# A change to a kernel

A Trainium2 kernel in Tile. Each change is traced through the code before it is run; then its result is given, and at the end why.

## The inputs

From the reference program:

~~~python
D_MODEL = 1024
BATCH = 1
SEQ = 1024
DEPTH = 2
N_MIXERS = 2
N_POOL_LAYERS = (DEPTH + 1) // 2
N_GDN_LAYERS = DEPTH // 2
PLE_DIM = 256
D_FF = 4 * D_MODEL
POOL_WINDOWS = (2, 4, 8, 16)
N_POOL_GROUPS = len(POOL_WINDOWS)
POOL_GROUP = D_MODEL // N_POOL_GROUPS
GDN_HEADS = 8
GDN_HEAD_DIM = 128
GDN_KEY_DIM = GDN_HEADS * GDN_HEAD_DIM
GDN_VAL_DIM = GDN_HEADS * GDN_HEAD_DIM
GDN_CONV_DIM = 2 * GDN_KEY_DIM + GDN_VAL_DIM
GDN_IN_DIM = GDN_CONV_DIM + GDN_VAL_DIM + 2 * GDN_HEADS
CONV_WIDTH = 4
CHUNK = 64
DEEPNORM_ALPHA = (2.0 * DEPTH) ** 0.25
DEEPNORM_BETA = (8.0 * DEPTH) ** -0.25
LN_EPS = 1e-5
RMS_EPS = 1e-6
L2_EPS = 1e-6
kernel_name = "pool_gdn_deepnorm_hybrid"
_drawn_inputs = setup_inputs
def setup_inputs(seed: int = 0) -> dict:
    key = jax.random.key(seed)
    ks = jax.random.split(key, 20)
    f32 = jnp.float32
    nrm = lambda k, s: jax.random.normal(k, s, f32)
    dt = jnp.exp(jax.random.uniform(ks[9], (N_GDN_LAYERS, GDN_HEADS), f32,
                                    math.log(1e-3), math.log(1e-1)))
    return {
        "x": nrm(ks[0], (BATCH, SEQ, D_MODEL)),
        "p": nrm(ks[1], (DEPTH, BATCH, SEQ, PLE_DIM)),
        "ln_gain": 1.0 + 0.02 * nrm(ks[2], (DEPTH, 2, D_MODEL)),
        "ln_bias": 0.02 * nrm(ks[3], (DEPTH, 2, D_MODEL)),
        "pool_w": nrm(ks[4], (N_POOL_LAYERS, N_POOL_GROUPS, POOL_GROUP, POOL_GROUP)) * (POOL_GROUP ** -0.5) * DEEPNORM_BETA,
        "pool_b": 0.02 * nrm(ks[5], (N_POOL_LAYERS, N_POOL_GROUPS, POOL_GROUP)),
        "pool_scale": 1.0 + 0.1 * nrm(ks[6], (N_POOL_LAYERS, D_MODEL)),
        "gdn_w_in": nrm(ks[7], (N_GDN_LAYERS, D_MODEL, GDN_IN_DIM)) * (D_MODEL ** -0.5),
        "gdn_conv": nrm(ks[8], (N_GDN_LAYERS, CONV_WIDTH, GDN_CONV_DIM)) * (CONV_WIDTH ** -0.5),
        "gdn_a_log": jnp.log(jax.random.uniform(ks[10], (N_GDN_LAYERS, GDN_HEADS), f32, 1.0, 16.0)),
        "gdn_dt_bias": dt + jnp.log(-jnp.expm1(-dt)),
        "gdn_norm_w": 1.0 + 0.02 * nrm(ks[11], (N_GDN_LAYERS, GDN_HEAD_DIM)),
        "gdn_w_out": nrm(ks[12], (N_GDN_LAYERS, GDN_VAL_DIM, D_MODEL)) * (GDN_VAL_DIM ** -0.5) * DEEPNORM_BETA,
        "mlp_w1": nrm(ks[13], (DEPTH, D_MODEL, D_FF)) * (D_MODEL ** -0.5),
        "mlp_w2": nrm(ks[14], (DEPTH, D_FF, D_MODEL)) * (D_FF ** -0.5) * DEEPNORM_BETA,
        "ple_gate_w": nrm(ks[15], (DEPTH, D_MODEL, D_MODEL)) * (D_MODEL ** -0.5),
        "ple_gate_b": 0.02 * nrm(ks[16], (DEPTH, D_MODEL)),
        "ple_proj": nrm(ks[17], (DEPTH, PLE_DIM, D_MODEL)) * (PLE_DIM ** -0.5),
    }
def setup_inputs(seed=0):
    import zlib
    import numpy as np
    out = dict(_drawn_inputs(seed))
    spreads = {}
    factors = {'pool_b': 3.969, 'gdn_a_log': 2.749, 'gdn_norm_w': 8.0, 'ple_gate_b': 8.0}
    for name, (base, spread) in spreads.items():
        noise = np.random.default_rng([zlib.crc32(name.encode()), seed]).standard_normal(out[name].shape)
        drawn = base * np.exp(spread * noise) if base else spread * noise
        out[name] = __import__('jax').numpy.asarray(drawn.astype(out[name].dtype))
    for name, factor in factors.items():
        out[name] = (out[name] * factor).astype(out[name].dtype)
    return out
~~~

## The kernel

This version passes the check below. Parts that the changes do not touch are left out, as marked.

~~~python
from contextlib import ExitStack
import concourse.bass as bass
import concourse.tile as tile
from concourse import mybir
from concourse._compat import with_exitstack
F32 = mybir.dt.float32
F32R = mybir.dt.float32r
BF16 = mybir.dt.bfloat16
I32 = mybir.dt.int32
AF = mybir.ActivationFunctionType
ALU = mybir.AluOpType
AX = mybir.AxisListType
P = 128
S = 1024
D = 1024
H = 8
WINDOWS = (2, 4, 8, 16)
# ... lines 18 to 26 left out
def trunk(ctx: ExitStack, tc: tile.TileContext, io: dict):
    nc = tc.nc
    V, A, G, T = nc.vector, nc.scalar, nc.gpsimd, nc.tensor
    const = ctx.enter_context(tc.tile_pool(name="const", bufs=1))
    big = ctx.enter_context(tc.tile_pool(name="big", bufs=10))
    wsm = ctx.enter_context(tc.tile_pool(name="wsm", bufs=2))
    rawp = ctx.enter_context(tc.tile_pool(name="rawp", bufs=3))
    tmp = ctx.enter_context(tc.tile_pool(name="tmp", bufs=6))
    psum = ctx.enter_context(tc.tile_pool(name="psum", bufs=8, space=bass.MemoryType.PSUM))
    dram = ctx.enter_context(tc.tile_pool(name="dram", bufs=1, space=bass.MemoryType.DRAM))
    uid = [0]
    def nm(s):
        uid[0] += 1
        return f"{s}_{uid[0]}"
    def new_big(dt, s):
        return big.tile([P, 4096], dt, tag="big", name=nm(s))
    def new_ps():
        return psum.tile([P, 512], F32, tag="ps", name=nm("ps"))
    def new_tmp(dt=F32, s="tmp"):
        return tmp.tile([P, 512], dt, tag="tmp", name=nm(s))
    def new_raw():
        return rawp.tile([P, 1024], F32, tag="raw", name=nm("raw"))
    h4 = lambda ap: ap.rearrange("p (h c) -> p h c", h=4)
    ps4 = lambda: h4(new_ps())
    def split(hi, lo, src):
        A.copy(hi, src)
        V.tensor_tensor(lo, src, hi.bitcast(F32), ALU.subtract)
    def mm3(ps, lh, ll, rh, rl, first, last, more=False):
        T.matmul(ps, lh, rh, start=first, stop=False, skip_group_check=more)
        T.matmul(ps, lh, rl, start=False, stop=False, skip_group_check=more)
        T.matmul(ps, ll, rh, start=False, stop=last, skip_group_check=more)
    def load_wsm(src, pool=None):
        raw = new_raw()
        nc.sync.dma_start(raw, src)
        wh, wl = ((pool or wsm).tile([P, 8, P], F32R, tag="raw" if pool else s, name=nm(s)) for s in ("wh", "wl"))
        split(wh, wl, raw.rearrange("p (k c) -> p k c", k=8))
        return wh, wl
    def load_ba():
        raw = new_raw().rearrange("p (k c) -> p k c", k=8)
# ... lines 66 to 78 left out
        for _ in range(3):
# ... lines 80 to 82 left out
    def new_stats():
        st = const.tile([P, 8, 16], F32, tag="lnsm", name=nm("lnsm"), bufs=2)
# ... lines 85 to 89 left out
        A.activation(junk, y, AF.Square, bias=nmu, accum_out=ss)
# ... lines 91 to 100 left out
        for _ in range(1 if root else 3):
# ... lines 102 to 110 left out
    def transpose_split(y, x, t):
        xh, xl, o = x[0][t // 4], x[1][t // 4], (t % 4) * P
# ... lines 113 to 131 left out
    def fetch_w(src, nh, kk):
        raw = new_raw().rearrange("p (k c) -> p k c", k=2)
# ... lines 134 to 139 left out
        for kk in range(4):
# ... lines 141 to 143 left out
    def gate_logits(x, wk, gb, t, nh):
        xh, xl, o = x[0][t // 4], x[1][t // 4], (t % 4) * P
# ... lines 146 to 153 left out
        ps = new_ps()
# ... lines 155 to 159 left out
    def embed0():
        pT, ple = (new_big(F32R, s).rearrange("p (z k c) -> p z k c", z=2, k=2) for s in ("pT", "ple"))
        def load(dst, src, c):
            raw = new_raw().rearrange("p (k c) -> p k c", k=2)
            nc.sync.dma_start(raw, src[:, c].rearrange("(k p) c -> p k c", p=P))
            split(dst[:, 0, :, c], dst[:, 1, :, c], raw)
# ... lines 166 to 170 left out
    def embed1(pool):
        w, nxt = {}, {}
        def load_w(nh):
            w[nh] = [pool.tile([P, 2, 512], F32R, tag=s, name=nm(s)) for s in ("plh", "pll")]
            raw = new_raw().rearrange("p (k c) -> p k c", k=2)
            nc.sync.dma_start(raw, io["ple"][1][:, cols(nh)].rearrange("(k p) c -> p k c", p=P))
            split(*w[nh], raw)
        def load_p(t, nh):
            raw = new_tmp(F32, "praw").rearrange("p (z k c) -> p z k c", z=2, k=2)
# ... lines 180 to 199 left out
    def gate(i, x, acc, wk, gb, early, pending):
        xh, xl = x
        done = dict(early)
# ... lines 203 to 214 left out
        two = lambda t: t.rearrange("p (k c) -> p k c", k=2)
        sub = lambda o, a, b: V.tensor_tensor(o, a, b, ALU.subtract)
        add = lambda o, a, b: V.tensor_tensor(o, a, b, ALU.add)
        ra, rb = {}, {}
        def new_t():
            t = new_big(F32R, "xt").rearrange("p (z k c) -> p z k c", z=2, k=4)
            return t[:, 0], t[:, 1]
        def cut(t, r):
            for e in range(2):
                split(t[0][:, 2 * e:2 * e + 2, :], t[1][:, 2 * e:2 * e + 2, :], r[e])
        def make_t1():
            for e in range(2):
                r = ra[e] = two(wsm.tile([P, 1024], F32, tag="wh", name=nm("ra")))
# ... lines 228 to 231 left out
        def make_t2():
            for e in range(2):
                r = rb[e] = two(wsm.tile([P, 1024], F32, tag="wl", name=nm("rb")))
                sub(r, f(b22h, e), ra[e])
                add(r, r, f(b22l, e))
            cut(t2, rb)
        def make_t3():
            for e in range(2):
                r = ra[e] = two(wsm.tile([P, 1024], F32, tag="wh", name=nm("ra")))
                sub(r, rb[e], f(b11h, e))
                sub(r, r, f(b11l, e))
        def make_t4():
            for e in range(2):
                sub(rb[e], f(b21h, e), rb[e])
                add(rb[e], rb[e], f(b21l, e))
        t1, t2 = new_t(), new_t()
        make_t1()
        between = {4: make_t2, 5: make_t3, 6: make_t4}
        for t in (4, 5, 6, 7, 0, 1, 2, 3):
            s = gate_logits(x, wk, gb, t, 1)
            gate_apply(i, acc, s, t, 1)
            if t in between:
                between[t]()
            if t == 0:
                t4 = b12h, b12l
# ... lines 257 to 263 stand in the diff
        add = lambda o, a, b: V.tensor_tensor(o, a, b, ALU.add)
        with tc.tile_pool(name=f"mlp{i}", bufs=5) as q:
            new_h = lambda s: q.tile([P, 2, 512], F32, tag="q", name=nm(s))
            place = {P5: 0, P1: 1, P2: 2, P4: 3, P6: 4, P7: 5, P3: 6}
            st = {}
            n_op = [0]
            def prep_a(p, k):
                if p not in st:
                    w = []
                    for f in range(2):
                        r = new_raw()
                        nc.sync.dma_start(r, io["w1"][i, 2 * p + f])
                        r = r.rearrange("p (k c) -> p k c", k=8)
                        w += [r[:, 0:4, :], r[:, 4:8, :]]
                    st[p] = dict(w=w, op={}, ps={}, h={})
                d = st[p]
                a11, a12, a21, a22 = d["w"]
                if k == P1:
                    src = a11
                elif k == P2:
                    src = a12
                elif k == P6:
                    add(a21, a21, a22)
                    sub(a11, a21, a11)
                    src = a11
                elif k == P5:
                    src = a21
                elif k == P7:
                    src = new_tmp(F32, "s3").rearrange("p (k c) -> p k c", k=4)
                    sub(src, a22, a11)
                elif k == P4:
                    src = a22
                else:
                    sub(a12, a12, a11)
                    src = a12
                o = wsm.tile([P, 2, 4, P], F32R, tag=("wl", "wh")[n_op[0] % 2], name=nm("wo"))
# ... lines 300 to 302 left out
            def multiply_a(p, k):
                d = st[p]
                o, ps, h = d["op"].pop(k), d["ps"], d["h"]
                bank = {P1: 0, P6: 0, P7: 0, P4: 0, P2: 1, P5: 2, P3: 2}[k]
                new = k in (P1, P2, P5)
# ... lines 308 to 334 left out
                elif k == P3:
# ... lines 336 to 338 left out
                    s2, s3, s4 = d23[:, 0], d23[:, 1], d4[:, 0]
# ... lines 340 to 351 left out
            def load_w2(n):
# ... lines 353 to 355 left out
                src = io["w2"][i].rearrange("(g f p) c -> f p g c", f=2, p=P)
# ... lines 357 to 405 left out
            chain = {}
            where = {P1: (0, 0, 0), P2: (0, 0, 1), P5: (1, 1, 0), P6: (0, 1, 0), P7: (1, 1, 1), P4: (1, 0, 1), P3: (0, 1, 1)}
            def take(k, tt):
                th, nh, last = where[k]
# ... lines 410 to 415 left out
            bank = {P1: 0, P6: 0, P7: 0, P4: 0, P2: 1, P5: 2, P3: 2}
            def multiply_b(k, gs, tt):
                new = k in (P1, P2, P5)
# ... lines 419 to 421 left out
                for g in gs:
                    lh, ll, rh, rl = ops[k, g]
                    for j in range(2):
                        mm3(chain[bank[k], tt], lh[:, j, o], ll[:, j, o], rh[:, j, :], rl[j],
                            new and g == 0 and j == 0, g == 7 and j == 1, not new)
                if gs[-1] == 7:
                    take(k, tt)
            def norm(t):
                layer_norm(acc(t), stats(t), g2, b2, True, None if out is None else out[t * P:(t + 1) * P, :])
            seq = [(k, g) for k in (P1, P5, P6, P7, P4, P2, P3) for g in range(8)]
            order = []
            for p in range(17):
                order += [(p, P1), (p - 1, P4), (p, P2), (p - 1, P3), (p, P6), (p, P5), (p, P7)]
            order = [o for o in order if 0 <= o[0] < 16]
            for n in range(3):
                prep_a(*order[n])
            cut_t3()
            for n, o in enumerate(order):
                if n + 3 < len(order):
                    prep_a(*order[n + 3])
                if n == len(order) - 2:
                    for c in range(4):
# ... lines 444 to 449 stand in the diff
                if (k, g) == (P2, 0):
                    gb = new_big(F32, "gb")
                    g2, b2 = gb[:, 0:D], gb[:, D:2 * D]
                    nc.sync.dma_start(g2, io["rows"][row].partition_broadcast(P))
# ... lines 454 to 459 stand in the diff
                    finish(g)
                if k == P3 and g0 <= g < 7:
                    continue
                last = (k, g) == (P3, 7)
                for tt in range(4):
                    if last and ahead and tt in (0, 3):
                        for f in ahead[tt]:
                            f()
                    multiply_b(k, range(g0, 8) if last else (g,), tt)
                    if last:
                        norm(4 + tt)
        return [lambda t=t: finish(t) for t in range(4, 8)]
    x2_d = dram.tile([S, D], F32, name="x2_d")
    sz_d = dram.tile([H, P, S], F32, name="sz_d")
# ... lines 474 to 479 stand in the diff
    h_d = [[dram.tile([7, P, 2, 512], F32, name=f"h{i}_{g}_d", tag=f"h{i}_{g}_d") for g in range(8)] for i in range(2)]
    xd_d = dram.tile([2, H, 8, 64, 64], F32, name="xd_d")
    identr = const.tile([P, P], F32R, name="identr")
    ident = identr.bitcast(F32)
    def layer0(pool):
        pload, pp = embed0()
        for f in pload[0:2]:
            f()
        stage = new_big(F32, "stage")
        praw = stage[:, 0:2048].rearrange("p (g k c) -> p g k c", g=4, k=2)
        for g in range(2):
            nc.sync.dma_start(praw[:, 2 * g:2 * g + 2], io["pool_w"][2 * g:2 * g + 2].rearrange("g (k p) c -> p g k c", p=P))
        psc = load_bc(pool, ROW_POOL_S)
        nxt = load_wsm(io["xTt"][0])
        braw = stage[:, 2048:3584]
        nc.sync.dma_start(braw, io["band"].rearrange("p a c -> p (a c)"))
        craw = stage[:, 3584:3840].rearrange("p (a c) -> p a c", a=2)
        nc.sync.dma_start(craw, io["cmats"][:, 0:7:6, :])
        pbr = pool.tile([P, D], F32, tag="bc", name="pbr")
        G.memset(pbr, 0.0)
        nc.sync.dma_start(pbr[0:1, :], io["rows"][ROW_POOL_B:ROW_POOL_B + 1, :])
        nc.sync.dma_start(pbr[32:33, :], io["rows"][ROW_POOL_B:ROW_POOL_B + 1, :])
# ... lines 502 to 515 left out
        acc = new_acc()
# ... lines 517 to 524 left out
        for step in range(11):
            if step == 1:
                g1, b1 = load_bc(pool, 0), load_bc(pool, 4)
# ... lines 528 to 549 left out
            if t < 8:
                xh, xl = nxt
# ... lines 552 to 572 left out
            if step == 3:
                wk = new_wk()
                load_w_half(wk, io["gate"][0], 0)
                gb = load_bc(pool, ROW_GATE_B)
            t = step - 3
            if 0 <= t < 8:
                if t % 4 == 0:
                    for z, s in zip(x1, ("xh", "xl")):
                        z.append(new_big(F32R, s).rearrange("p (k c) -> p k c", k=8))
                transpose_split(acc(t), x1, t)
            t = step - 5
            if 0 <= t < 4:
                early.append((t, gate_logits(x1, wk, gb, t, 0)))
        return *gate(0, x1, acc, wk, gb, early, []), acc
    with tc.tile_pool(name="l0", bufs=4) as pool:
        r1, cut_t3, acc = layer0(pool)
    x2 = new_xT()
    def finish(t, acc=acc):
        nc.sync.dma_start(x2_d[t * P:(t + 1) * P, :], acc(t))
        transpose_split(acc(t), x2, t)
    first = {}
    def load_first(key, pool):
# ... lines 595 to 608 stand in the diff
        cr = pool.tile([P, 5, P], F32R, name="cr")
        V.tensor_copy(cr, raw)
        um, lm, ones, _, fold = (cr[:, a].bitcast(F32) for a in range(5))
        lmr = cr[:, 1]
        cw = pool.tile([P, 24, 4], F32, name="cw")
        nc.sync.dma_start(cw, io["conv"])
        nw = pool.tile([P, 1], F32, name="nw")
        nc.sync.dma_start(nw, io["norm_w"])
        hr = pool.tile([P, 2, 64], F32, name="hr")
        nc.sync.dma_start(hr, io["hrow"].partition_broadcast(P))
        halo = pool.tile([P, 24, 3], F32, name="halo")
        ba = pool.tile([P, S], F32, tag="u", name="ba")
        for s in ("beta", "ea", "g", "gl", "kn", "rk", "rt", "qn"):
            g[s] = sm(pool, s)
        for s in ("vs", "ca", "rs", "rs2"):
            g[s] = sm(gd, s)
        ghr = sm(pool, "gh", F32R)
        esuf = ex[:, 1, :]
        v3 = lambda t: t.rearrange("p (n h) -> p n h", n=8)
        def gates():
            pst = new_ps().rearrange("p (n c) -> p n c", n=8)
# ... lines 630 to 639 left out
            V.tensor_scalar(s1, e, 2.0, None, ALU.add)
# ... lines 641 to 644 left out
            for c in (15, 13, 11, 9, 7, 5, 3):
                V.scalar_tensor_tensor(q, q, 1.0 / c, s2, ALU.add, ALU.mult)
            V.scalar_tensor_tensor(q, q, 1.0, s1, ALU.add, ALU.mult)
            V.tensor_scalar(z, z, 0.0, None, ALU.max)
            V.scalar_tensor_tensor(z, q, 2.0, z, ALU.mult, ALU.add)
            V.scalar_tensor_tensor(g["g"], ea, -1.0, z, ALU.mult, ALU.mult)
            V.tensor_copy(ghr, g["g"])
            V.tensor_tensor(g["gl"], g["g"], ghr.bitcast(F32), ALU.subtract)
            V.tensor_scalar(beta, beta, 1.0, None, ALU.add)
            V.reciprocal(beta, beta)
        def sums():
            psx = new_ps()[:, 0:192].rearrange("p (a c) -> p a c", a=3)
# ... lines 657 to 662 stand in the diff
            rh, rl = new_tmp(F32R, "dh"), new_tmp(F32R, "dl")
            c = n * 8 + gi * 4
            m4 = um.unsqueeze(1).broadcast_to([P, 4, P])
            V.tensor_tensor(h4(rh), m4, bc4(ghr.bitcast(F32)[:, c:c + 4]), ALU.mult)
            V.tensor_tensor(h4(rl), m4, bc4(g["gl"][:, c:c + 4]), ALU.mult)
            masked[gi, n] = rh, rl
        def decay(gi, n):
            rh, rl = masked.pop((gi, n))
            ps = new_ps()
            T.matmul(ps, lmr, rh, start=True, stop=False)
            T.matmul(ps, lmr, rl, start=False, stop=True)
            e = new_tmp(F32, "e")
            A.activation(e, ps, AF.Exp)
            G.affine_select(h4(dec[gi][:, n, :]), h4(e), [[0, 4], [1, P]], base=0, channel_multiplier=-1,
                            compare_op=ALU.is_ge, fill=0.0)
            nc.sync.dma_start(dt_d[n, gi], dec[gi][:, n, :])
        def norm2(tiles, out, h, half):
            ps = ps4()
            for j in range(4):
                T.transpose(ps[:, j, :], chunk(tiles, half * 4 + j, h), ident)
            s = h4(new_tmp())
            if out is g["kn"]:
                A.activation(s, ps, AF.Square)
                kt = h4(new_tmp(F32, "kt"))
                A.copy(kt, ps)
                nc.sync.dma_start(kt_d[half * 4:half * 4 + 4, :, h, :].rearrange("n p c -> p n c"), kt)
                V.tensor_reduce(v3(out)[:, half * 4:half * 4 + 4, h], s, AX.X, ALU.add)
                return
            for j in range(4):
                c = (half * 4 + j) * 8 + h
                A.activation(s[:, j, :], ps[:, j, :], AF.Square, accum_out=out[:, c:c + 1])
# ... lines 694 to 702 left out
        def couple(h, half):
            ps = ps4()
            at = h4(new_tmp(F32, "at"))
# ... lines 706 to 717 left out
            nc.sync.dma_start(a21_d[h, ns].rearrange("n i j -> i n j"), at[0:64, :, 64:128])
        lanes = {}
        def lanes_load():
            L = new_big(F32, "L").rearrange("p (i j) -> p i j", i=64)
            nc.sync.dma_start(L, ad_d.rearrange("b h n i j -> (b h n) i j"))
            lanes["L"] = L
        def substitute(m):
            L = lanes["L"]
            u = pool.tile([P, 1024], F32, tag="u", name=nm("u"))
            w = 63 - m
            parts, o = [], 0
            for a, b in ((0, m // 2), (m // 2, m)):
                if b > a:
                    n = (b - a) * w
                    parts.append((a, b, u[:, o:o + n].rearrange("p (i j) -> p i j", j=w)))
                    o += n
            for a, b, v in parts:
                shape = [P, b - a, w]
                V.tensor_tensor(v, L[:, a:b, m:m + 1].broadcast_to(shape), L[:, m:m + 1, m + 1:64].broadcast_to(shape), ALU.mult)
            for a, b, v in parts:
                V.tensor_tensor(L[:, a:b, m + 1:64], L[:, a:b, m + 1:64], v, ALU.add)
        def lanes_store():
# ... lines 740 to 751 stand in the diff
            rsqrt(rs, qn, g["rt"])
# ... lines 753 to 765 stand in the diff
                G.memset(xin[:, 0:3], 0.0)
            A.copy(xin[:, 3:515], ps)
            A.activation(y, ps, AF.Copy, scale=cw[:, j, 3:4])
            if not hf:
# ... lines 770 to 776 stand in the diff
            A.activation(sg, sg, AF.Copy, scale=nw[:, 0:1])
# ... lines 778 to 787 stand in the diff
        for u, f in zip((0, 1, 1, 2), left):
            at(u, f)
        at(3, gates)
        at(5, sums)
        todo = [(gi, n) for gi in range(2) for n in range(8)]
        for k, (gi, n) in enumerate(todo):
# ... lines 794 to 800 stand in the diff
            at(u, scales, h0, h1)
# ... lines 802 to 826 stand in the diff
        fin = None
        for u, (s, h, hf) in enumerate(units):
            wh, wl = weights(u)
            weights(u + 1)
            ps = new_ps()
            for k in range(8):
                if s == "ba":
                    T.matmul(ps, wh[k // 4][:, k % 4, :], xh[hf][:, k, :], start=k == 0, stop=False)
                    T.matmul(ps, wh[k // 4][:, k % 4, :], xl[hf][:, k, :], start=False, stop=k == 7)
                else:
                    mm3(ps, wh[:, k, :], wl[:, k, :], xh[hf][:, k, :], xl[hf][:, k, :], k == 0, k == 7)
            fin = None
            if s == "ba":
                A.copy(ba[:, cols(hf)], ps)
            elif s == "z":
                z_out(h, hf, ps)
            else:
                fin = conv_a(s, h, jof[s] + h, hf, ps)
            for f in side.get(u, []):
# ... lines 846 to 860 stand in the diff
                szt = wsm.tile([P, 8, P], F32, tag="wl", name=nm("szt"))
            else:
                first = new_big(F32, "first").rearrange("p (a h c) -> p a h c", a=4, h=8)
                X, szt = first[:, 0], first[:, 1]
            G.memset(X[64:128, :, 0:64], 0.0)
            nc.sync.dma_start(X[0:64, :, 0:64], xd_d[0, :, n].rearrange("h i j -> i h j"))
            nc.sync.dma_start(X[64:128, :, 64:128], xd_d[1, :, n].rearrange("h i j -> i h j"))
# ... lines 868 to 874 stand in the diff
            ctr = new_big(F32, "ctr").rearrange("p (a h c) -> p a h c", a=8, h=4)
            if n < 7:
                nc.sync.dma_start(ctr[:, 0:2].rearrange("p a h c -> p (a h c)"), kt_d[n].rearrange("p h c -> p (h c)"))
            pre[n] = dict(X=X, szt=szt, t11=t11, dt=dts, c=ctr)
        def merge_a(n):
            d = pre[n]
            pw = new_ps().rearrange("p (h c) -> p h c", h=8)
            for h in range(8):
                T.matmul(pw[64:128, h, :], d["X"][0:64, h, 64:128], d["t11"][:, h, :], start=True, stop=True)
            d["wt"] = new_tmp(F32, "wt").rearrange("p (h c) -> p h c", h=8)
            A.copy(d["wt"][64:128], pw[64:128])
        def merge_b(n):
            d = pre[n]
            px = new_ps().rearrange("p (h c) -> p h c", h=8)
            for h in range(8):
                T.matmul(px[0:64, h, :], d["wt"][64:128, h, :], d["X"][64:128, h, 64:128], start=True, stop=True)
            A.copy(d["X"][0:64, :, 64:128], px[0:64])
        def kq(n, gi):
            d = pre[n]
            pq = ps4()
            for j, h in enumerate(groups[gi][1]):
# ... lines 896 to 952 left out
        def norm(n):
# ... lines 954 to 957 left out
            for gi in range(2):
                for j in range(4):
                    A.activation(junk[:, 0:P], d["c"][:, 6 + gi, j], AF.Square, accum_out=ss[:, gi * 4 + j:gi * 4 + j + 1])
            c = slice(n * 8, n * 8 + 8)
            V.tensor_tensor(ms, ss, g["rs2"][:, c], ALU.mult)
            V.tensor_scalar(ms, ms, RMS_EPS, None, ALU.add)
            rsqrt(r, ms, t)
            V.tensor_tensor(r, r, g["rs"][:, c], ALU.mult)
        def turn(n, gi):
            d = pre[n]
            o = d["c"][:, 6 + gi]
            for j in range(4):
                c = 16 + gi * 4 + j
                A.activation(o[:, j], o[:, j], AF.Copy, scale=d["f"][:, c:c + 1])
            if gi == 0 and n % 4 == 0:
                oT.append(new_big(F32, "oT").rearrange("p (h c) -> p h c", h=8))
            pt = ps4()
            for j in range(4):
                T.transpose(pt[:, j, :], d["c"][:, 6 + gi, j], ident)
            V.tensor_tensor(oT[n // 4][:, g4(gi), (n % 4) * P:(n % 4 + 1) * P], pt, d["szt"][:, g4(gi), :], ALU.mult)
        def both(f, n):
            if 0 <= n < 8:
                f(n, 0)
# ... lines 981 to 986 stand in the diff
            merge_b(0)
# ... lines 988 to 993 stand in the diff
            def w_step(n, z):
                nonlocal wk
                kk = {(4, 2): 0, (5, 0): 1, (5, 2): 2, (6, 0): 3, (6, 1): 4}.get((n, z))
                if kk is None:
                    return
                if kk == 0:
                    wk = new_wk()
                else:
                    split_w(wk, kk - 1, raw.pop(kk - 1))
                if kk < 4:
# ... lines 1004 to 1009 stand in the diff
                    load(n + 1)
                    merge_a(n + 1)
                if n == 7:
                    fill.pop(0)()
                both(solve, n)
                w_step(n, 0)
                both(kq, n + 1)
                if 2 <= n < 5:
                    pp.pop(0)()
                both(state_out, n)
                if n == 7:
                    fill.pop(0)()
# ... lines 1022 to 1027 left out
                norm(n)
                if n == 6:
                    for t in range(8):
                        nc.sync.dma_start(acc(t), x2_d[t * P:(t + 1) * P, :])
                w_step(n, 2)
                if n == 5:
                    acc = new_acc()
                    fill = [lambda t=t: mix_out(oT, wk, acc, stats, t, 0) for t in range(8)]
            for k, f in enumerate(fill):
                if k == 4:
                    both(turn, 7)
                f()
# ... lines 1040 to 1046 stand in the diff
        else:
            oh = wsm.tile([P, 8, P], F32R, tag="wh", name=nm("oh"))
            ol = wsm.tile([P, 8, P], F32R, tag="wl", name=nm("ol"))
        split(oh, ol, oT[t // 4][:, :, (t % 4) * P:(t % 4 + 1) * P])
        ps = new_ps()
        for k in range(8):
            mm3(ps, oh[:, k, :], ol[:, k, :], wk[0][:, k, :], wk[1][:, k, :], k == 0, k == 7)
# ... lines 1054 to 1064 stand in the diff
    with tc.tile_pool(name="l1", bufs=4) as pool:
        g1, b1 = load_bc(pool, 2), load_bc(pool, 6)
        x3 = new_xT()
        left = []
        load_w_half(wk, io["w_out"], 1)
        for t in range(8):
            mix_out(oT, wk, acc, stats, t, 1)
            layer_norm(acc(t), stats(t), g1, b1, True)
            left.append(lambda t=t: transpose_split(acc(t), x3, t))
            if len(left) > 3:
                left.pop(0)()
        gb = load_bc(pool, ROW_GATE_B + 1)
        load_w_half(wk, io["gate"][1], 0)
        r1, cut_t3 = gate(1, x3, acc, wk, gb, [], left)
    mlp(1, r1, cut_t3, acc, 3, out=io["out"])
def _layout(i):
# ... lines 1081 to 1084 left out
    x = i["x"].reshape(S, D)
# ... lines 1086 to 1093 left out
    ba = np.zeros((D, P), f)
# ... lines 1095 to 1113 left out
    two = np.zeros((P, P))
    two[0], two[32] = 1.0, 1.0
# ... lines 1116 to 1120 left out
    first = [np.where((d >= 0) & (d < w), 1.0 / np.minimum(k[None, :] + 1.0, w), 0.0) - eye for w in WINDOWS]
    a["band"] = np.stack(cur + prev + first, axis=1).astype(f)
    return {n: np.ascontiguousarray(v) for n, v in a.items()}
def kernel(**inputs):
# ... lines 1125 to 1129 left out
    io = {n: nc.dram_tensor(f"in_{n}", a.shape, F32, kind="ExternalInput").ap() for n, a in arrays.items()}
    io["out"] = nc.dram_tensor("out_0_dram", (S, D), F32, kind="ExternalOutput").ap()
# ... lines 1132 to 1135 left out
~~~

## The check

Each version is built for the chip and then run in the instruction-level simulator with its race detector on. The run must end, and the outputs must be finite and agree with the reference within bounds. A version can fail by a data race, a semaphore race, a deadlock, NaN or inf, wrong values, a read of memory that it has not written, or a refusal by the build. The simulator fills memory that was never written with NaN and refuses most reads of bytes that still belong to an earlier tile. Tile gives a tile its slot at its first write; tiles of one tag take their slots in the order in which the code first writes them, while other ready work may be reordered; a deadlock over slots is found when the kernel is built.

## Change 1, to the kernel above

~~~diff
--- before.py
+++ after.py
@@ -257,7 +257,8 @@
                 cut(t4, rb)
         t3 = new_t()
         return [(b11h, b11l), (b21h, b21l), t2, t1, t3, t4, (b22h, b22l)], lambda: cut(t3, ra)
-    def mlp(i, r1, cut_t3, acc, row, finish=None, ahead=None, out=None):
+    def mlp(i, r1, cut_t3, acc, row, finish=None, ahead=None, out=None, side=()):
+        side = list(side)
         P1, P2, P6, P5, P7, P4, P3 = range(7)
         stats = new_stats()
         sub = lambda o, a, b: V.tensor_tensor(o, a, b, ALU.subtract)
@@ -444,6 +445,8 @@
                         load_w2(c)
                     prep_b(*seq[0])
                 multiply_a(*o)
+                if side and 4 <= n < 108 and n * 64 // 112 != (n - 1) * 64 // 112:
+                    side.pop(0)()
             for n, (k, g) in enumerate(seq):
                 if n % 2 == 0 and 4 + n // 2 < 16:
                     load_w2(4 + n // 2)
@@ -454,6 +457,8 @@
                     nc.sync.dma_start(b2, io["rows"][row + 4].partition_broadcast(P))
                 if n + 1 < len(seq):
                     prep_b(*seq[n + 1])
+                if side and n >= 8:
+                    side.pop(0)()
                 if k == P2 and g % 2:
                     norm(g // 2)
                 if k == P3 and g < 4 and finish:
@@ -474,6 +479,39 @@
     dt_d = dram.tile([8, 2, P, 512], F32, name="dt_d")
     pp_d = dram.tile([2, 2, 8, P, 512], F32, name="pp_d")
     kt_d = dram.tile([8, P, H, P], F32, name="kt_d")
+    kqv_d = dram.tile([8, P, 3, H, P], F32, name="kqv_d")
+    jof = {"ba": 32, "K": 8, "Q": 0, "z": 24, "V": 16}
+    pairs = [("Q", 0), ("V", 0), ("z", 2), ("Q", 2), ("V", 2), ("z", 4), ("Q", 4), ("V", 4), ("Q", 6), ("V", 6), ("z", 6)]
+    ws_d = [dram.tile([7, P, 2, 512], F32, name=f"ws{p}_d", tag=f"ws{p}_d") for p in range(len(pairs))]
+    def pair_parts(p):
+        j = jof[pairs[p][0]] + pairs[p][1]
+        t = {}
+        add = lambda o, a, b: V.tensor_tensor(o, a, b, ALU.add)
+        def load(key, f, z):
+            t[key] = new_tmp(F32, key)
+            nc.sync.dma_start(t[key], io["w_in"][j + f][:, 4 * z:4 * z + 4, :].rearrange("p k c -> p (k c)"))
+        def cut(k, src=None):
+            hi, lo = new_tmp(F32R, "hi"), t.pop("lo") if src is None else new_tmp(F32R, "lo")
+            src = lo.bitcast(F32) if src is None else src
+            split(hi, lo, src)
+            nc.sync.dma_start(ws_d[p][k][:, 0], hi.bitcast(F32))
+            nc.sync.dma_start(ws_d[p][k][:, 1], lo.bitcast(F32))
+        def s3():
+            t["lo"] = new_tmp(F32R, "lo")
+            add(t["lo"].bitcast(F32), t["a1"], t["b1"])
+            cut(4)
+        def s_of(k, o, a):
+            add(t[o], t[o], t[a])
+            cut(k, t[o])
+        return [lambda: (load("a1", 0, 0), load("b1", 1, 0)),
+                lambda: (load("b2", 1, 1), cut(0, t["a1"])),
+                s3,
+                lambda: cut(5, t["b2"]),
+                lambda: (s_of(3, "b1", "b2"), load("a2", 0, 1)),
+                lambda: s_of(2, "a1", "b1"),
+                lambda: cut(1, t["a2"]),
+                lambda: s_of(6, "a2", "a1")]
+    parts = [f for p in range(len(pairs)) for f in pair_parts(p)]
     ad_d = dram.tile([2, H, 8, 64, 64], F32, name="ad_d")
     a21_d = dram.tile([H, 8, 64, 64], F32, name="a21_d")
     t_d = dram.tile([H, 8, 64, 64], F32, name="t_d")
@@ -595,14 +633,14 @@
         first[key] = load_ba() if key[0] == "ba" else load_wsm(io["w_in"][8 + key[1]], pool)
     ahead = {0: [lambda: load_first(("ba", 0), None), lambda: load_first(("K", 0), rawp)],
              3: [lambda: load_first(("K", 1), None)]}
-    left = mlp(0, r1, cut_t3, acc, 1, finish, ahead)
+    left = mlp(0, r1, cut_t3, acc, 1, finish, ahead, side=parts)
     def sm(pool, s, dt=F32):
         return pool.tile([P, 64], dt, tag=s, name=nm(s))
     def bc4(ap):
         return ap.unsqueeze(2).broadcast_to([P, 4, P])
     def chunk(tiles, n, h):
         return tiles[n // 4][:, h, (n % 4) * P:(n % 4 + 1) * P]
-    def project(gd, pool, x2, left, first, heads, g, ex, ahead):
+    def project(gd, pool, x2, left, first, g, ex, ahead, load0):
         xh, xl = x2
         raw = new_raw().rearrange("p (a c) -> p a c", a=8)[:, 0:5, :]
         nc.sync.dma_start(raw, io["cmats"][:, 1:6, :])
@@ -657,6 +695,7 @@
             for a, m in enumerate((um, lm, ones)):
                 T.matmul(psx[:, a, :], m, g["g"], start=True, stop=True)
             A.activation(ex, psx, AF.Exp)
+        K = [new_big(F32, "K").rearrange("p (h c) -> p h c", h=8) for _ in range(2)]
         dec = [new_big(F32, "dec").rearrange("p (n c) -> p n c", n=8) for _ in range(2)]
         masked = {}
         def decay_rhs(gi, n):
@@ -740,12 +779,11 @@
             L = lanes["L"]
             V.memset(L.rearrange("p i j -> p (i j)")[:, 0:4096:65], 1.0)
             nc.sync.dma_start(xd_d.rearrange("b h n i j -> (b h n) i j"), L)
-            lanes["Lt"] = new_big(F32, "Lt").rearrange("p (i j) -> p i j", i=64)
         def lanes_turn(q):
-            L, lt, c = lanes["L"], lanes["Lt"], slice(q * 8, q * 8 + 8)
-            A.copy(lt[0:64, c], L[0:64].rearrange("p i j -> p j i")[:, c])
-            if q == 7:
-                nc.sync.dma_start(t_d.rearrange("h n i j -> (h n) i j"), lt[0:64])
+            L, c = lanes["L"], slice(q * 8, q * 8 + 8)
+            lt = new_tmp(F32, "lt")[0:64].rearrange("p (i j) -> p i j", i=8)
+            A.copy(lt, L[0:64].rearrange("p i j -> p j i")[:, c])
+            nc.sync.dma_start(t_d.rearrange("h n i j -> (h n) i j")[:, c], lt)
         def q_scales():
             qn, rs, rs2 = g["qn"], g["rs"], g["rs2"]
             V.tensor_scalar(qn, qn, L2_EPS, None, ALU.add)
@@ -753,13 +791,9 @@
             V.tensor_scalar(rs, rs, 128.0 ** -0.5, None, ALU.mult)
             V.tensor_tensor(rs2, rs, rs, ALU.mult)
             V.tensor_scalar(rs2, rs2, 1.0 / 128.0, None, ALU.mult)
-        def head_tile(s, hf):
-            if (s, hf) not in heads:
-                heads[s, hf] = new_big(F32, s).rearrange("p (h c) -> p h c", h=8)
-            return heads[s, hf]
         def conv_a(s, h, j, hf, ps):
             xin = pool.tile([P, 516], F32, tag="xin", name=nm("xin"), bufs=2)
-            y = head_tile(s, hf)[:, h, :]
+            y = K[hf][:, h, :]
             if hf:
                 G.tensor_copy(xin[:, 0:3], halo[:, j, :])
             else:
@@ -770,7 +804,114 @@
                 G.tensor_copy(halo[:, j, :], xin[:, 512:515])
             for c in (2, 1, 0):
                 V.scalar_tensor_tensor(y, xin[:, c:c + 512], cw[:, j, c:c + 1], y, ALU.mult, ALU.add)
-            return lambda: A.activation(y, y, AF.Silu)
+            def fin():
+                A.activation(y, y, AF.Silu)
+                nc.sync.dma_start(kqv_d[hf * 4:hf * 4 + 4, :, 0, h, :].rearrange("n p c -> p n c"),
+                                  y.rearrange("p (n c) -> p n c", n=4))
+            return fin
+        def by_pairs(pool, ts, b):
+            P1, P2, P6, P5, P7, P4, P3 = range(7)
+            right = {P1: b[1, 1], P2: b[2, 1], P6: ts[2], P5: ts[1], P7: ts[3], P4: ts[4], P3: b[2, 2]}
+            slots = (("wl", wsm), ("wh", wsm), ("raw", rawp), ("wl", wsm), ("wh", wsm), ("raw", rawp), ("raw", rawp))
+            st, todo = {}, {}
+            bank_of = {P1: 0, P6: 0, P7: 0, P4: 0, P2: 1, P5: 2, P3: 2}
+            def later(n, f, *a):
+                todo.setdefault(n, []).append(lambda: f(*a))
+            def prep(n):
+                p, k = order[n]
+                tag, pl_ = slots[n % 7]
+                o = pl_.tile([P, 2, 4, P], F32R, tag=tag, name=nm("wp"))
+                nc.sync.dma_start(o.bitcast(F32).rearrange("p z k c -> p (z k c)"), ws_d[p][k].rearrange("p z c -> p (z c)"))
+                st.setdefault(p, dict(op={}, ps={}))["op"][k] = o
+            def head(s, h, x, y, n):
+                if s == "z":
+                    A.activation(y, x, AF.Silu)
+                    A.activation(y, y, AF.Copy, scale=nw[:, 0:1])
+                    nc.sync.dma_start(sz_d[h], y)
+                    return
+                j = jof[s] + h
+                A.activation(y, x, AF.Copy, scale=cw[:, j, 3:4])
+                for c in (2, 1, 0):
+                    d = 3 - c
+                    V.scalar_tensor_tensor(y[:, d:S], x[:, 0:S - d], cw[:, j, c:c + 1], y[:, d:S], ALU.mult, ALU.add)
+                later(n + 1, done, s, h, y, n + 1)
+            def done(s, h, y, n):
+                A.activation(y, y, AF.Silu)
+                y8 = y.rearrange("p (n c) -> p n c", n=8)
+                nc.sync.dma_start(kqv_d[:, :, 1 if s == "Q" else 2, h, :].rearrange("n p c -> p n c"), y8)
+                if s == "Q":
+                    for half in range(2):
+                        later(n + 1 + half, norm_q, y8, h, half)
+            def norm_q(y8, h, half):
+                ps = ps4()
+                for j in range(4):
+                    T.transpose(ps[:, j, :], y8[:, half * 4 + j, :], ident)
+                q = h4(new_tmp())
+                for j in range(4):
+                    c = (half * 4 + j) * 8 + h
+                    A.activation(q[:, j, :], ps[:, j, :], AF.Square, accum_out=g["qn"][:, c:c + 1])
+            def multiply(n):
+                p, k = order[n]
+                d = st[p]
+                s, h = pairs[p]
+                o, bank = d["op"].pop(k), bank_of[k]
+                new = k in (P1, P2, P5)
+                if new:
+                    d["ps"][bank] = new_ps()
+                ps = d["ps"][bank]
+                for kk in range(4):
+                    mm3(ps, o[:, 0, kk, :], o[:, 1, kk, :], right[k][0][:, kk, :], right[k][1][:, kk, :],
+                        new and kk == 0, kk == 3, not new)
+                if k == P1:
+                    d["x"] = new_big(F32, "xy").rearrange("p (a c) -> p a c", a=4)
+                x = d["x"]
+                x11, x12, x21, x22 = x[:, 0, 0:512], x[:, 0, 512:S], x[:, 1, 0:512], x[:, 1, 512:S]
+                if k == P1:
+                    A.copy(x11, ps)
+                elif k == P2:
+                    V.tensor_tensor(x11, ps, x11, ALU.add)
+                elif k == P6:
+                    A.copy(x12, ps)
+                elif k == P7:
+                    A.copy(x22, ps)
+                    V.scalar_tensor_tensor(x22, d["ps"][2], -1.0, x22, ALU.mult, ALU.subtract)
+                elif k == P4:
+                    A.activation(x21, ps, AF.Copy, scale=-1.0)
+                    later(n + 1, head, s, h + 1, x[:, 1], x[:, 3], n + 1)
+                elif k == P3:
+                    V.tensor_tensor(x12, ps, x12, ALU.add)
+                    later(n + 1, head, s, h, x[:, 0], x[:, 2], n + 1)
+                    del st[p]
+            order = []
+            for p in range(len(pairs) + 1):
+                order += [(p, P1), (p - 1, P4), (p, P2), (p - 1, P3), (p, P6), (p, P5), (p, P7)]
+            order = [o for o in order if 0 <= o[0] < len(pairs)]
+            m, room = 62, 0.0
+            steps = {}
+            last = len(order) - 9
+            for n, (p, k) in enumerate(order[:last]):
+                room += 2.72 - (0.4 if pairs[p][0] == "z" else 1.45)
+                while n > 2 and m > 0 and (room > 0 or n == last - 1):
+                    steps.setdefault(n, []).append(m)
+                    room -= 0.4 + 2.1e-3 * m * (63 - m)
+                    m -= 1
+            for q in range(8):
+                later(last + 1 + q // 2, lanes_turn, q)
+            later(last, lanes_store)
+            for n in range(5):
+                prep(n)
+            for n in range(len(order) + 4):
+                if n + 5 < len(order):
+                    prep(n + 5)
+                if n < len(order):
+                    multiply(n)
+                for f in todo.pop(n, []):
+                    f()
+                for m in steps.get(n, []):
+                    substitute(m)
+                if n == len(order) - 3:
+                    load0()
+            assert not todo
         def z_out(h, hf, ps):
             sg = new_tmp()
             A.activation(sg, ps, AF.Silu)
@@ -778,10 +919,7 @@
             nc.sync.dma_start(sz_d[h, :, cols(hf)], sg)
         units = [("ba", 0, 0), ("K", 0, 0), ("K", 1, 0), ("ba", 0, 1), ("K", 0, 1), ("K", 1, 1)]
         units += [("K", h, hf) for h in range(2, 8) for hf in range(2)]
-        units += [("Q", h, hf) for h in range(8) for hf in range(2)]
-        units += [("z", h, hf) for h in range(8) for hf in range(2)]
-        units += [("V", h, hf) for hf in range(2) for h in range(8)]
-        jof = {"ba": 32, "K": 8, "Q": 0, "z": 24, "V": 16}
+        units += [("z", h, hf) for h in range(2) for hf in range(2)]
         side = {}
         def at(u, f, *a):
             side.setdefault(u, []).append(lambda: f(*a))
@@ -794,7 +932,6 @@
             u = (5, 6, 8, 10, 11, 13, 15, 16)[k // 2]
             at(u, decay_rhs, gi, n)
             at(u + 1, decay, gi, n)
-        K = [head_tile("K", 0), head_tile("K", 1)]
         for k, (h, hf) in enumerate([(0, 0), (1, 0), (0, 1), (1, 1)] + [(h, hf) for h in range(2, 8) for hf in range(2)]):
             at(4 + k, norm2, K, g["kn"], h, hf)
         for h0, h1, u in ((0, 4, 11), (4, 6, 15), (6, 8, 19)):
@@ -802,25 +939,48 @@
         for k, u in enumerate((12, 12, 13, 13, 14, 14, 15, 15, 16, 17, 16, 18, 19, 19, 19, 19)):
             at(u, couple, k // 2, k % 2)
         at(20, lanes_load)
-        m, room = 62, 0.0
-        for u in range(22, 58):
-            room += 2.2 if u < 34 else 4.2 if u < 50 else 1.5
-            while m > 0 and (room > 0 or u == 57):
-                at(u, substitute, m)
-                room -= 0.4 + 2.1e-3 * m * (63 - m)
-                m -= 1
-        at(58, lanes_store)
-        for q in range(8):
-            at(58 + q // 2, lanes_turn, q)
-        for k in range(16):
-            at(36 + k, lambda k=k: norm2([heads["Q", 0], heads["Q", 1]], g["qn"], k // 2, k % 2))
-        for u, f in ahead:
-            at(u, f)
+        r1, r2, ts = None, {}, {}
+        b = {(r, c): (xh[c - 1][:, 4 * r - 4:4 * r, :], xl[c - 1][:, 4 * r - 4:4 * r, :]) for r in (1, 2) for c in (1, 2)}
+        two = lambda z, e: z[:, 2 * e:2 * e + 2, :]
+        part = lambda z, e: two(z, e).bitcast(F32)
+        pl = lambda o, a, b_: V.tensor_tensor(o, a, b_, ALU.add)
+        mi = lambda o, a, b_: V.tensor_tensor(o, a, b_, ALU.subtract)
+        def new_r(t):
+            return t.rearrange("p (k c) -> p k c", k=2)
+        def neg_mi(o, a, bb, e):
+            V.scalar_tensor_tensor(o, a, -1.0, part(bb[0], e), ALU.mult, ALU.subtract)
+            mi(o, o, part(bb[1], e))
+        def cut(k, e, r):
+            split(two(ts[k][0], e), two(ts[k][1], e), r)
+        def new_t(*ks):
+            for k in ks:
+                t = new_big(F32R, "t").rearrange("p (z k c) -> p z k c", z=2, k=4)
+                ts[k] = t[:, 0], t[:, 1]
+        def right_a(e):
+            r = new_r(pool.tile([P, 1024], F32, tag="u", name=nm("r")))
+            mi(r, part(b[1, 1][0], e), part(b[1, 2][0], e))
+            pl(r, r, part(b[1, 1][1], e))
+            mi(r, r, part(b[1, 2][1], e))
+            cut(1, e, r)
+            r2[e] = new_r(new_raw())
+            neg_mi(r2[e], r, b[2, 2], e)
+            cut(2, e, r2[e])
+        def right_b(e):
+            r = new_r(pool.tile([P, 1024], F32, tag="u", name=nm("r")))
+            neg_mi(r, r2[e], b[1, 1], e)
+            cut(3, e, r)
+            neg_mi(r2[e], r2[e], b[2, 1], e)
+        at(8, new_t, 1, 2)
+        for u, f_, e in ((9, right_a, 0), (11, right_a, 1), (18, right_b, 0), (19, right_b, 1)):
+            at(u, f_, e)
+        at(17, new_t, 3)
+        for u, f_ in ahead:
+            at(u, f_)
         w = dict(first)
         def weights(k):
             if k < len(units):
                 s, h, hf = units[k]
-                key = (s, h) if s != "V" else (s, h, hf)
+                key = (s, h)
                 if key not in w:
                     w[key] = load_ba() if s == "ba" else load_wsm(io["w_in"][jof[s] + h])
                 return w[key]
@@ -846,15 +1006,27 @@
                 f()
             if fin:
                 fin()
+        for e in range(2):
+            split(two(b[1, 2][0], e), two(b[1, 2][1], e), r2[e])
+        ts[4] = b[1, 2]
+        by_pairs(pool, ts, b)
         q_scales()
-    def chain(gd, heads, g, ex):
-        hc = lambda s, n, h: heads[s, n // 4][:, h, n % 4 * P:(n % 4 + 1) * P]
+    def chain(gd, g, ex):
+        kqv = {}
+        hc = lambda s, n, h: kqv[n][:, "KQV".index(s), h, :]
         eg, esuf, etot = ex[:, 0, :], ex[:, 1, :], ex[:, 2, :]
         oT = []
         pre = {}
         St = None
         groups = ((0, range(0, 4)), (1, range(4, 8)))
         g4 = lambda gi: slice(gi * 4, gi * 4 + 4)
+        def load_kqv(n):
+            if n < 8:
+                t = kqv[n] = new_big(F32, "kqv")[:, 0:3072].rearrange("p (a h c) -> p a h c", a=3, h=8)
+                for a in (slice(0, 2), slice(2, 3)):
+                    nc.sync.dma_start(t[:, a].rearrange("p a h c -> p (a h c)"), kqv_d[n][:, a].rearrange("p a h c -> p (a h c)"))
+        def load_sz(szt, n):
+            nc.sync.dma_start(szt, sz_d[:, :, n * P:(n + 1) * P].rearrange("h d t -> d h t"))
         def load(n):
             if n:
                 X = wsm.tile([P, 8, P], F32, tag="wh", name=nm("X"))
@@ -868,7 +1040,8 @@
             nc.sync.dma_start(X[0:64, :, 64:128], a21_d[:, n].rearrange("h i j -> i h j"))
             t11 = gd.tile([64, 8, 64], F32, tag="t11", name=nm("t11"), bufs=2)
             nc.sync.dma_start(t11, t_d[:, n].rearrange("h i j -> i h j"))
-            nc.sync.dma_start(szt, sz_d[:, :, n * P:(n + 1) * P].rearrange("h d t -> d h t"))
+            if n:
+                load_sz(szt, n)
             dt = new_raw().rearrange("p (g c) -> p g c", g=2)
             nc.sync.dma_start(dt, dt_d[n].rearrange("g p c -> p g c"))
             dts = [h4(dt[:, gi, :]) for gi in range(2)]
@@ -981,6 +1154,7 @@
                 f(n, 1)
         late = {}
         def prepare():
+            load_sz(pre[0]["szt"], 0)
             both(kq, 0)
             merge_a(0)
             both(kv, 0)
@@ -988,6 +1162,7 @@
         def run(pool, stats):
             nonlocal St
             St = pool.tile([P, 8, P], F32, tag="S", name="St")
+            load_kqv(1)
             fill = []
             pp = embed1(pool)
             wk, raw = None, {}
@@ -1004,6 +1179,7 @@
                     raw[kk] = fetch_w(io["w_out"], 0, kk)
             for n in range(8):
                 both(state_in, n)
+                load_kqv(n + 2)
                 if n:
                     pp.pop(0)()
                 if n < 7:
@@ -1040,7 +1216,10 @@
                 if pp:
                     pp.pop(0)()
             return oT, wk, acc
-        return lambda: load(0), prepare, run
+        def load0():
+            load_kqv(0)
+            load(0)
+        return load0, prepare, run
     def mix_out(oT, wk, acc, stats, t, nh):
         if nh == 0 and t in (1, 3):
             oh, ol = (rawp.tile([P, 8, P], F32R, tag="raw", name=nm(s)) for s in ("oh", "ol"))
@@ -1054,11 +1233,12 @@
         a = acc(t)[:, cols(nh)]
         V.scalar_tensor_tensor(a, a, ALPHA, ps, ALU.mult, ALU.add, accum_out=stats(t)[:, nh:nh + 1])
     with tc.tile_pool(name="gd", bufs=1) as gd:
-        heads, g = {}, {}
+        g = {}
         ex = gd.tile([P, 3, 64], F32, name="ex")
-        load0, prepare, run = chain(gd, heads, g, ex)
+        load0, prepare, run = chain(gd, g, ex)
         with tc.tile_pool(name="gdp", bufs=1) as pool:
-            project(gd, pool, x2, left, first, heads, g, ex, [(64, load0), (65, prepare)])
+            project(gd, pool, x2, left, first, g, ex, [], load0)
+            prepare()
         with tc.tile_pool(name="gdc", bufs=1) as pool:
             stats = new_stats()
             oT, wk, acc = run(pool, stats)
~~~

### Trace

1. The hunks, in order.
- `mlp` takes `side`, and pops one closure per trip at some trips of both loops.
- New DRAM: `kqv_d` [8,P,3,H,P] and eleven `ws_d` [7,P,2,512]. `pair_parts` yields 8 closures per pair (tag "tmp"), 88 in all.
- `project` loses `heads`; `K` is two "big" tiles. `lanes_turn` uses "tmp" tiles and eight DMAs instead of `Lt`. `conv_a` stores K to `kqv_d`.
- `by_pairs`: 11 pairs of heads, 7 products each; its own tiles have tags wl, wh, raw, ps, big, tmp.
- Units shrink to 22; `right_a`, `right_b` and `ts` are added (tags "u", "raw", "big").
- `chain` reads K, Q, V through `load_kqv`; the `szt` load of chunk 0 moves to `prepare`, after `project`.

2. Are all parts popped? `order` has 16*7 = 112 entries. For n = 4..107, n*64//112 goes from 1 (n = 3) to 61 (n = 107), which is 60 pops. The remaining 28 go at n = 8..35 of the 56-entry `seq`. All 88 closures are traced before `project`, so each `ws_d[p][k]` is written before `prep` reads it.

3. Are the seven operands algebraically right? With a1=a11, b1=a21, a2=a12, b2=a22, the slots hold: 0 a11, 4 a11+a21, 5 a22, 3 a21+a22, 2 a11+a21+a22, 1 a12, 6 a12+a11+a21+a22. This is Winograd's scheme with the second row negated: slots 3 and 2 hold -S1 and -S2, slot 4 holds S3, slot 6 holds S4.
On the right, `right_a` gives r = b11-b12 = -T1, and `neg_mi` gives -r-b22 = -T2. `right_b` gives T2-b11 = b22-b12 = T3, then T2-b21 = T4. The signs cancel in P5 and P6; slot 5 times T4 adds a22*T4, which is the -P4 that is wanted.

4. Outputs. P1: x11 = P1, then P2 is added. P6: x12 = P1+P6, and P3 adds bank 2 (P5+P3). P7: x22 = -(P5) - (P1+P6+P7), reading bank 2 before P3, since the order is P6, P5, P7. P4: x21 = -(bank 0). The negated row is undone. The `scalar_tensor_tensor` takes one PSUM tensor, which VectorE allows; the Trainium skill's PSUM page bars only a second PSUM tensor input.

5. Accumulation groups: bank 0 starts at P1 and bank 2 at P5, each with `new and kk == 0`; every `new_ps()` is [P,512] fp32, a full bank. No second group opens in a live bank, so the zero region that the Trainium skill's PSUM page describes touches nothing else.

6. Does `ts[4] = b[1, 2]` overwrite something still needed? The splits stand after the unit loop, so every projection and both `right_` functions read b12 earlier. In `right`, b12 is named only through `ts[4]`. The write is a tracked write after read.

7. "tmp", 6 slots. In a pair the first two closures hold a1, b1, b2 and then hi, lo: five. `s3` holds a1, b1, b2, lo, hi: five. After `s_of(3)` b2 is dead and a2 arrives, so with hi, lo again five. Between closures at most three persist, leaving three for the layer's temporaries, some of which stand in omitted lines. `lo` in `cut(4)` is updated in place after `hi` is copied, which the split permits.

8. "wl"/"wh"/"raw" in `by_pairs`. Prefetch is five ahead: at n=1 raw holds products 2, 5, 6, exactly three; at n=4 it holds 5, 6 and takes 9. wl at n=2 holds 3 and takes 7; at n=5 holds 7 and takes 10. `r2` holds two raw slots from u=9 until the final splits, leaving one for each `load_wsm`; K head 0, whose wh and wl sit in `rawp`, is finished at u=4. Product 2 waits for the splits, which are earlier code. `dt` in `load0` comes after the last prep (n=71).

9. "big", 10 slots. Before u=18: x2 4, K 2, dec 2, t1 and t2, ten. ts3 is first written at u=18 and L at u=20: both need K or dec to end. Their readers, the couples and norms through u=19, need neither ts3 nor L, so slots come free without a cycle. In `by_pairs`: x2 4, ts 3, L 1, and two `xy`, ten again. Does a third `xy` lock up? For p=0: P3 at 8, head 9, done 10, `norm_q` 11 and 12. Pair 2's P1 is also trip 12, and its copy to x11 comes before the second `norm_q` in the code. That copy must wait for `norm_q`, which needs only y8, a PSUM bank and a tmp. It can be issued ahead of the blocked copy, because other ready work may be reordered. This is the tightest place, but no cycle forms.

10. DRAM order at `load0`, trip 74. Block p=10 starts at 68, so (9,P3) is 71, its head 72, `done` 73: the last V store precedes `load_kqv(0)`. `lanes_store` is at 68 and turns at 69..72, after the last substitute at 67. The last z heads fall at 76 and 77, after `load(0)`; `load_sz(pre[0]["szt"], 0)` sits in `prepare`, so the read follows. K chunks were stored by `fin`.

11. Convolution and norms: y starts as tap 3, then `y[:, d:S]` adds `x[:, 0:S-d]` with d = 3-c; the first d columns see implicit zeros, matching the halo memset. `norm_q` fills 4 pairs*2 heads*8 chunks = 64 columns of qn, before `q_scales`. `assert not todo` holds: the latest key is 77, the loop ends at 80.

12. In `run`, kqv(1) is loaded first and kqv(n+2) in trip n, so `kq(n+1)` finds its tile. Mid trip n=5: kqv 6, 7; ctr about three; oT 2; wk 2: nine, all released by work on earlier chunks. `acc` is first written at the end of n=6, with kqv 7, ctr 6 and 7, oT 2, wk 2: eight plus two.

13. Shape of `io["w_in"]`: `[:, 4*z:4*z+4, :]` needs four dims, while `load_wsm` passes one item to a [P,1024] tile. `_layout`'s deciding lines are left out, so this is not a finding. `o.bitcast(F32)` filled by DMA and then read as F32R carries values already rounded by `split`; the builder's check on that is not visible.

14. Weighing: algebra, counts and DRAM order close. The riskiest access is the third `xy` tile in ten "big" slots, closed by `later(n + 1 + half, norm_q, y8, h, half)` depending on nothing behind the blocked copy. The forecast is a pass; the residue is a slot deadlock or a build refusal in unseen lines.

Verdict before the run: it passes the check (chance of passing: 73 in 100).

### Result

The version passed the check. It also gave the right result on a Trainium2 chip.

## Why change 1 passed

A near version produced NaN or inf:

~~~text
NonfiniteError: sz_d_76 has 32768 nan elements, 25%
~~~

From that version to this one:

~~~diff
--- before.py
+++ after.py
@@ -1026,4 +1026,6 @@
                 for a in (slice(0, 2), slice(2, 3)):
                     nc.sync.dma_start(t[:, a].rearrange("p a h c -> p (a h c)"), kqv_d[n][:, a].rearrange("p a h c -> p (a h c)"))
+        def load_sz(szt, n):
+            nc.sync.dma_start(szt, sz_d[:, :, n * P:(n + 1) * P].rearrange("h d t -> d h t"))
         def load(n):
             if n:
@@ -1039,5 +1041,6 @@
             t11 = gd.tile([64, 8, 64], F32, tag="t11", name=nm("t11"), bufs=2)
             nc.sync.dma_start(t11, t_d[:, n].rearrange("h i j -> i h j"))
-            nc.sync.dma_start(szt, sz_d[:, :, n * P:(n + 1) * P].rearrange("h d t -> d h t"))
+            if n:
+                load_sz(szt, n)
             dt = new_raw().rearrange("p (g c) -> p g c", g=2)
             nc.sync.dma_start(dt, dt_d[n].rearrange("g p c -> p g c"))
@@ -1152,4 +1155,5 @@
         late = {}
         def prepare():
+            load_sz(pre[0]["szt"], 0)
             both(kq, 0)
             merge_a(0)
~~~

The place that could most easily break is chunk 0's read of `sz_d`. `by_pairs` calls `load0()` at `n == len(order) - 3`, trip 74 of 77 products. The last pair is `("z", 6)`: its P4 is trip 75 and its P3 trip 76, and `later(n + 1, head, ...)` writes `sz_d[7]` at 76 and `sz_d[6]` at 77. In the near version `load` issued the `szt` read for n = 0 at trip 74, ahead of both writes in the code, so no dependency could make it wait for them.

The message agrees: the slice for chunk 0 has 8*128*128 = 131072 elements, and two unwritten heads are 2*128*128 = 32768, 25%. The message names `sz_d` but not the line that reads it; the diff moves only chunk 0's read of `sz_d`, and the count fits exactly.

The passing version guards the read with `if n:` and puts `load_sz(pre[0]["szt"], 0)` in `prepare`, called after `project` returns. The K, Q and V reads can stay at trip 74, because the last V `done` is trip 73. The deciding rule is one that this pair of runs bears out: a read waits only for writes traced before it. The NaN comes from the simulator's fill of unwritten memory.

The trace in hindsight. The forecast was right. Step 10 decided it: it placed the last z heads at 76 and 77, after `load(0)`, and found the `szt` read in `prepare`. Step 14 ranked the third `xy` tile as riskiest, while the near version broke at step 10's place.

Step 8 is false: "`r2` holds two raw slots from u=9"; `right_a` runs at 9 and 11, so one slot is held from 9 and two from 11. Step 12 is false: "kqv 7, ctr 6 and 7, oT 2, wk 2: eight"; the sum is 1+2+2+2 = 7. Step 6 is false in one clause: only `right_a` reads b12, while `right_b` reads `r2`, b11 and b21; its conclusion stands. Step 8's "Product 2 waits for the splits" does not follow either: with `r2` in two of the three raw slots, product 2 can take the third once the last `load_wsm` is done with it, and product 5 is the first that needs a slot of `r2`.

Step 12's tile counts for `wk` and `acc`, step 7's layer temporaries and step 13's `w_in` shape rest on left-out lines. The pass settles the doubts about slots, the `w_in` shape and the F32R load.

To carry over. When a prefetch is moved ahead of the end of the loop that produces its data through DRAM, compute the trip of the last deferred write for each buffer it reads, and compare that with the trip of the prefetch; one buffer may be complete while another is not.
